# A sixth slot for the streamed expert weights, paid for by a smaller DMA scratch area, with the early load schedule and the output buffer's slot adjusted to match

A Trainium2 kernel in Tile, reviewed for correctness before it was run.

## The reference

~~~python
import jax, jax.numpy as jnp
from jax import lax
import numpy as np
D_MODEL = 2048
BATCH = 1
SEQ = 256
DEPTH = 1
POOL_WINDOWS = (2, 4, 8, 16)
N_POOL_GROUPS = len(POOL_WINDOWS)
POOL_WIDTH = D_MODEL // 2
POOL_GROUP = POOL_WIDTH // N_POOL_GROUPS
HEAD_DIM = 128
ATTN_WIDTH = D_MODEL // 2
ATTN_HEADS = ATTN_WIDTH // HEAD_DIM
MOBA_BLOCK = 256
MOBA_TOPK = 3
Q_CHUNK = 64
IN_PROJ_WIDTH = POOL_WIDTH + 3 * ATTN_WIDTH + 2 * D_MODEL
N_GROUPS = 4
EXPERTS_PER_GROUP = 4
N_EXPERTS = N_GROUPS * EXPERTS_PER_GROUP
EXPERT_TOPK = 2
D_EXPERT = D_MODEL // 2
RMS_EPS = 1e-6
NEG_INF = -1e30
kernel_name = "hybrid_pool_moba_hmoe_block"
def rms_norm(x, g):
    xf = x.astype(jnp.float32)
    y = xf * lax.rsqrt(jnp.mean(xf * xf, axis=-1, keepdims=True) + RMS_EPS)
    return (y * g.astype(jnp.float32)).astype(x.dtype)
def alibi_slopes(n_heads):
    return jnp.exp2(-8.0 * jnp.arange(1, n_heads + 1, dtype=jnp.float32) / n_heads)
def pool_mixer(u, w_pool, pool_scale):
    B, S, _ = u.shape
    ug = u.reshape(B, S, N_POOL_GROUPS, POOL_GROUP).astype(jnp.float32)
    cs = jnp.cumsum(ug, axis=1)
    t = jnp.arange(S)
    pooled = []
    for gi, w in enumerate(POOL_WINDOWS):
        c = cs[:, :, gi]
        c_prev = jnp.pad(c, ((0, 0), (w, 0), (0, 0)))[:, :S]
        cnt = jnp.minimum(t + 1, w).astype(jnp.float32)[None, :, None]
        pooled.append((c - c_prev) / cnt)
    pooled = jnp.stack(pooled, axis=2)
    mixed = (pooled - ug).astype(u.dtype)
    y = jnp.einsum('bsgc,gcd->bsgd', mixed, w_pool).reshape(B, S, POOL_WIDTH)
    return y * pool_scale
def moba_attention(q, k, v):
    B, S, H, Dh = q.shape
    s_pad = -(-S // MOBA_BLOCK) * MOBA_BLOCK
    pad = ((0, 0), (0, 0), (0, s_pad - S), (0, 0))
    qh = jnp.pad(q.transpose(0, 2, 1, 3), pad)
    kh = jnp.pad(k.transpose(0, 2, 1, 3), pad)
    vh = jnp.pad(v.transpose(0, 2, 1, 3), pad)
    nb = s_pad // MOBA_BLOCK
    topk = min(MOBA_TOPK, nb)
    kb = kh.reshape(B, H, nb, MOBA_BLOCK, Dh)
    vb = vh.reshape(B, H, nb, MOBA_BLOCK, Dh)
    kmean = jnp.mean(kb.astype(jnp.float32), axis=3)
    slopes = alibi_slopes(H)
    scale = HEAD_DIM ** -0.5
    nq = s_pad // Q_CHUNK
    qc = qh.reshape(B, H, nq, Q_CHUNK, Dh).transpose(2, 0, 1, 3, 4)
    b_ar = jnp.arange(B)[:, None, None, None]
    h_ar = jnp.arange(H)[None, :, None, None]
    blk_pos = jnp.arange(MOBA_BLOCK)
    def chunk(args):
        qi, ci = args
        t = ci * Q_CHUNK + jnp.arange(Q_CHUNK)
        own = (ci * Q_CHUNK) // MOBA_BLOCK
        gate = jnp.einsum('bhqd,bhnd->bhqn', qi.astype(jnp.float32), kmean)
        gate = jnp.where(jnp.arange(nb) < own, gate, NEG_INF)
        _, idx = lax.top_k(gate, topk)
        valid = idx < own
        kg = kb[b_ar, h_ar, idx]
        vg = vb[b_ar, h_ar, idx]
        s_sel = jnp.einsum('bhqd,bhqkcd->bhqkc', qi, kg).astype(jnp.float32) * scale
        pos_sel = idx[..., None] * MOBA_BLOCK + blk_pos
        dist_sel = (t[None, None, :, None, None] - pos_sel).astype(jnp.float32)
        s_sel = jnp.where(valid[..., None], s_sel - slopes[None, :, None, None, None] * dist_sel, NEG_INF)
        ko = lax.dynamic_index_in_dim(kb, own, axis=2, keepdims=False)
        vo = lax.dynamic_index_in_dim(vb, own, axis=2, keepdims=False)
        s_own = jnp.einsum('bhqd,bhcd->bhqc', qi, ko).astype(jnp.float32) * scale
        pos_own = own * MOBA_BLOCK + blk_pos
        dist_own = (t[:, None] - pos_own[None, :]).astype(jnp.float32)
        s_own = jnp.where((dist_own >= 0)[None, None], s_own - slopes[None, :, None, None] * dist_own[None, None], NEG_INF)
        scores = jnp.concatenate([s_sel.reshape(B, H, Q_CHUNK, topk * MOBA_BLOCK), s_own], axis=-1)
        p = jax.nn.softmax(scores, axis=-1).astype(v.dtype)
        p_sel = p[..., :topk * MOBA_BLOCK].reshape(B, H, Q_CHUNK, topk, MOBA_BLOCK)
        p_own = p[..., topk * MOBA_BLOCK:]
        return (jnp.einsum('bhqkc,bhqkcd->bhqd', p_sel, vg)
                + jnp.einsum('bhqc,bhcd->bhqd', p_own, vo))
    outs = lax.map(chunk, (qc, jnp.arange(nq, dtype=jnp.int32)))
    out = outs.transpose(1, 0, 3, 2, 4).reshape(B, s_pad, H * Dh)
    return out[:, :S]
def hier_moe(h, w_r_group, b_r_group, w_r_expert, b_r_expert, w_gate, w_up, w_down):
    hf = h.astype(jnp.float32)
    g_logits = hf @ w_r_group.astype(jnp.float32) + b_r_group.astype(jnp.float32)
    g_prob = jax.nn.softmax(g_logits, axis=-1)
    g_w, g_idx = lax.top_k(g_prob, 1)
    e_logits = jnp.einsum('bsd,gde->bsge', hf, w_r_expert.astype(jnp.float32)) + b_r_expert.astype(jnp.float32)
    e_logits = jnp.take_along_axis(e_logits, g_idx[..., None], axis=2)[:, :, 0]
    top_v, top_i = lax.top_k(e_logits, EXPERT_TOPK)
    top_w = jax.nn.softmax(top_v, axis=-1) * g_w
    flat_i = g_idx * EXPERTS_PER_GROUP + top_i
    combine = jnp.sum(jax.nn.one_hot(flat_i, N_EXPERTS, dtype=jnp.float32) * top_w[..., None], axis=-2)
    a = jnp.einsum('bsd,edf->bsef', h, w_gate)
    u = jnp.einsum('bsd,edf->bsef', h, w_up)
    hid = jax.nn.silu(a) * u * combine[..., None].astype(h.dtype)
    return jnp.einsum('bsef,efd->bsd', hid, w_down)
def setup_inputs(seed: int = 0) -> dict:
    key = jax.random.key(seed)
    ks = jax.random.split(key, 18)
    f32 = jnp.float32
    L = DEPTH
    def nrm(k, shape, scale):
        return jax.random.normal(k, shape, f32) * scale
    return {
        "x": nrm(ks[0], (BATCH, SEQ, D_MODEL), 1.0),
        "norm_mix": 1.0 + nrm(ks[1], (L, D_MODEL), 0.02),
        "w_in": nrm(ks[2], (L, D_MODEL, IN_PROJ_WIDTH), D_MODEL ** -0.5),
        "w_pool": nrm(ks[3], (L, N_POOL_GROUPS, POOL_GROUP, POOL_GROUP), POOL_GROUP ** -0.5),
        "pool_scale": 1.0 + nrm(ks[4], (L, POOL_WIDTH), 0.02),
        "w_branch_pool": nrm(ks[5], (L, POOL_WIDTH, D_MODEL), POOL_WIDTH ** -0.5),
        "w_branch_attn": nrm(ks[6], (L, ATTN_WIDTH, D_MODEL), ATTN_WIDTH ** -0.5),
        "w_out": nrm(ks[7], (L, D_MODEL, D_MODEL), D_MODEL ** -0.5),
        "norm_ffn": 1.0 + nrm(ks[8], (L, D_MODEL), 0.02),
        "w_r_group": nrm(ks[9], (L, D_MODEL, N_GROUPS), D_MODEL ** -0.5),
        "b_r_group": nrm(ks[10], (L, N_GROUPS), 0.01),
        "w_r_expert": nrm(ks[11], (L, N_GROUPS, D_MODEL, EXPERTS_PER_GROUP), D_MODEL ** -0.5),
        "b_r_expert": nrm(ks[12], (L, N_GROUPS, EXPERTS_PER_GROUP), 0.01),
        "w_gate": nrm(ks[13], (L, N_EXPERTS, D_MODEL, D_EXPERT), D_MODEL ** -0.5),
        "w_up": nrm(ks[14], (L, N_EXPERTS, D_MODEL, D_EXPERT), D_MODEL ** -0.5),
        "w_down": nrm(ks[15], (L, N_EXPERTS, D_EXPERT, D_MODEL), D_EXPERT ** -0.5),
        "norm_final": 1.0 + nrm(ks[16], (D_MODEL,), 0.02),
    }
def reference(x, norm_mix, w_in, w_pool, pool_scale, w_branch_pool, w_branch_attn, w_out,
              norm_ffn, w_r_group, b_r_group, w_r_expert, b_r_expert, w_gate, w_up, w_down,
              norm_final):
    B, S, _ = x.shape
    splits = [POOL_WIDTH, POOL_WIDTH + ATTN_WIDTH, POOL_WIDTH + 2 * ATTN_WIDTH,
              POOL_WIDTH + 3 * ATTN_WIDTH, POOL_WIDTH + 3 * ATTN_WIDTH + D_MODEL]
    for l in range(DEPTH):
        h = rms_norm(x, norm_mix[l])
        proj = h @ w_in[l]
        u_pool, q, k, v, gl_pool, gl_attn = jnp.split(proj, splits, axis=-1)
        y_pool = pool_mixer(u_pool, w_pool[l], pool_scale[l]) @ w_branch_pool[l]
        qh = q.reshape(B, S, ATTN_HEADS, HEAD_DIM)
        kh = k.reshape(B, S, ATTN_HEADS, HEAD_DIM)
        vh = v.reshape(B, S, ATTN_HEADS, HEAD_DIM)
        y_attn = moba_attention(qh, kh, vh) @ w_branch_attn[l]
        merged = jax.nn.sigmoid(gl_pool) * y_pool + jax.nn.sigmoid(gl_attn) * y_attn
        x = x + merged @ w_out[l]
        h = rms_norm(x, norm_ffn[l])
        x = x + hier_moe(h, w_r_group[l], b_r_group[l], w_r_expert[l], b_r_expert[l],
                         w_gate[l], w_up[l], w_down[l])
    return rms_norm(x, norm_final)
_drawn_inputs = setup_inputs
def setup_inputs(seed=0):
    import zlib
    import numpy as np
    out = dict(_drawn_inputs(seed))
    spreads = {}
    factors = {'norm_mix': 4.903,
     'pool_scale': 2.81,
     'norm_ffn': 7.661,
     'b_r_group': 27.344,
     'b_r_expert': 22.725,
     'norm_final': 24.525}
    for name, (base, spread) in spreads.items():
        noise = np.random.default_rng([zlib.crc32(name.encode()), seed]).standard_normal(out[name].shape)
        drawn = base * np.exp(spread * noise) if base else spread * noise
        out[name] = __import__('jax').numpy.asarray(drawn.astype(out[name].dtype))
    for name, factor in factors.items():
        out[name] = (out[name] * factor).astype(out[name].dtype)
    return out
~~~

## The kernel before

This version passed the check below.

~~~python
import math
from contextlib import ExitStack
import numpy as np
import concourse.bass as bass
import concourse.tile as tile
from concourse import mybir
from concourse._compat import with_exitstack
from concourse.bass import ds
F32 = mybir.dt.float32
F32R = mybir.dt.float32r
I32 = mybir.dt.int32
U32 = mybir.dt.uint32
BF16 = mybir.dt.bfloat16
AF = mybir.ActivationFunctionType
ALU = mybir.AluOpType
AX = mybir.AxisListType
PSUM = bass.MemoryType.PSUM
P = 128
D = 2048
S = 256
NT = S // P
KD = D // P
PW = 1024
HD = 128
NH = 8
NE = 16
NG = 4
DE = 1024
WINDOWS = (2, 4, 8, 16)
EPS = 1e-6
CAP = 64
NP = NE // 2
BIG = 1e30
KC = 4
CH = KC * 512
NRAW, NXW, NLW = 2, 5, 2
RW = 32
NBUSY = 40
NWARM = 18
@with_exitstack
def block_kernel(ctx, tc, A):
    nc = tc.nc
    out = A["out"]
    pe, act, dve, pool, sp = nc.tensor, nc.scalar, nc.vector, nc.gpsimd, nc.sync
    const = ctx.enter_context(tc.tile_pool(name="const", bufs=1))
    acc = const.tile([P, NT, D], F32, name="acc")
    ident = const.tile([P, P], F32, name="ident")
    tri = const.tile([P, 2, P], BF16, name="tri")
    iota = const.tile([P, CAP + 1], F32, name="iota")
    sel4 = const.tile([P, RW], F32, name="sel4")
    gmix = const.tile([P, KD], F32, name="gmix")
    gffn = const.tile([P, KD], F32, name="gffn")
    pscale = const.tile([P, 8], F32, name="pscale")
    br = const.tile([P, RW], F32, name="br")
    st = const.tile([P, 64], F32, name="st")
    halfc = const.tile([P, 2], F32, name="halfc")
    posm = const.tile([P, NT, NE], F32, name="posm")
    W = const.tile([P, NT, NE], F32, name="W")
    ovf = const.tile([P, 1], I32, name="ovf")
    gfin = const.tile([KD, P], F32, name="gfin")
    wraw = ctx.enter_context(tc.tile_pool(name="wraw", bufs=NRAW))
    ps = ctx.enter_context(tc.tile_pool(name="ps", bufs=2, space=PSUM))
    def pmm(shape=(P, 512), **k):
        return ps.tile(list(shape), F32, name="mm", bufs=4, **k)
    def ptp(shape=(P, 512)):
        return ps.tile(list(shape), F32, name="tp", bufs=2)
    def psc(shape=(P, 512)):
        return ps.tile(list(shape), F32, name="sc", bufs=2)
    act.dma_start(out=gmix, in_=A["norm_mix"])
    pool.memset(halfc, -0.5)
    def sum_eps(ssq, v):
        dve.tensor_reduce(v, ssq, AX.X, ALU.add)
        dve.tensor_scalar(v, v, 1.0 / D, EPS, ALU.mult, ALU.add)
    def rms(part, v0, rstd, k):
        v, y, z = (st[:, c + k:c + k + 1] for c in (40, 42, 44))
        pool.tensor_scalar(v, part, 1.0 / D, v0, ALU.mult, ALU.add)
        pool.tensor_tensor(y, v, halfc[:, 0:1], ALU.pow)
        pool.tensor_tensor(z, y, y, ALU.mult)
        pool.tensor_tensor(z, z, v, ALU.mult)
        pool.tensor_scalar(z, z, -0.5, 1.5, ALU.mult, ALU.add)
        pool.tensor_tensor(rstd, y, z, ALU.mult)
    d16 = [ctx.enter_context(tc.tile_pool(name=f"d16{i}", bufs=1, side="right")) for i in range(2)]
    dense = ctx.enter_context(ExitStack())
    dw, dn = (dense.enter_context(tc.tile_pool(name=n, bufs=2, side="right")) for n in ("dw", "dn"))
    astack = ExitStack()
    atp = astack.enter_context(tc.tile_pool(name="atp", bufs=2, side="right"))
    xstack = ExitStack()
    xp = xstack.enter_context(tc.tile_pool(name="xp", bufs=1))
    xp.tile([P, 24], F32, name="shift")
    xh = xp.tile([P, KD, S], F32R, name="xh")
    xl = xp.tile([P, KD, S], F32R, name="xl")
    dist = atp.tile([P, 384], F32, name="dist", bufs=1)
    warm = atp.tile([P, 256], BF16, name="warm", bufs=1)
    dve.memset(warm, 1.0)
    wps = psc((P, 256))
    for _ in range(NWARM):
        pe.matmul(wps, warm[:, 0:P], warm, start=True, stop=True)
    wr = dn.tile([P, KD, RW], F32, name="wr", bufs=1)
    def home(i, name, dtype, shape):
        return d16[i].tile(list(shape), dtype, name=name, tag="home", bufs=1)
    acts = [home(i, f"act{i}", F32, (P, 2, D)) for i in range(2)]
    def act8(i, a, b):
        return acts[i // 2][:, i % 2, 0:a * b].rearrange("p (a b) -> p a b", b=b)
    def t2(name, shape=(P, 512), dtype=F32):
        return dn.tile(list(shape), dtype, name=name, tag="t2", bufs=4)
    def split_raw(src, raw, parts, also=None):
        n = CH // parts
        for i in range(parts):
            c = slice(i * n, (i + 1) * n)
            sp.dma_start(out=raw[:, c], in_=src[:, c])
        res = []
        for h in range(2):
            wh = dw.tile([P, CH // 2], F32R, name="wh", bufs=2)
            wl = dw.tile([P, CH // 2], F32R, name="wl", bufs=2)
            m = min(n, CH // 2)
            for i in range(CH // 2 // m):
                c = slice(i * m, (i + 1) * m)
                o = slice(h * CH // 2 + i * m, h * CH // 2 + (i + 1) * m)
                act.copy(wh[:, c], raw[:, o])
                if also is not None:
                    also(2 * h + i)
                dve.tensor_tensor(wl[:, c], raw[:, o], wh[:, c].bitcast(F32), ALU.subtract)
            res.append((wh.rearrange("p (k n) -> p k n", n=512), wl.rearrange("p (k n) -> p k n", n=512)))
        return res
    def project(src, nchunk, stat, before=None, loaded=None, parts=1, after=None, also=None):
        res = [pmm() for _ in range(NT)]
        K = nchunk * KC
        for c in range(nchunk):
            if before is not None:
                before(c)
            if c % 2 == 0:
                raw = wraw.tile([P, 2 * CH], F32, name="raw")
            halves = split_raw(src[c], raw[:, c % 2 * CH:(c % 2 + 1) * CH], parts, also if c == 0 else None)
            if loaded is not None:
                loaded(c)
            def high(ki, t):
                k = c * KC + ki
                w = halves[ki // 2][0][:, ki % 2]
                pe.matmul(res[t], stat(0, k, t), w, start=(k == 0), stop=False)
                pe.matmul(res[t], stat(1, k, t), w, start=False, stop=False)
            def low(ki, t):
                k = c * KC + ki
                pe.matmul(res[t], stat(0, k, t), halves[ki // 2][1][:, ki % 2], start=False, stop=(k == K - 1))
            if after is not None and c == nchunk - 1:
                for t in range(NT):
                    for h in range(2):
                        for f in (high, low):
                            for ki in range(2):
                                f(2 * h + ki, t)
                    after(res, t)
            else:
                for h in range(2):
                    for f in (high, low):
                        for ki in range(2):
                            for t in range(NT):
                                f(2 * h + ki, t)
        return res
    rstd = st[:, 2:4]
    xt = [act8(1 + i, 8, S) for i in range(2)]
    def turned(k):
        return xt[k // 8][:, k % 8]
    def load_xt(c, eng, cuts):
        i = 0
        for j in cuts:
            eng.dma_start(out=xt[c // 2][:, 4 * c % 8 + i:4 * c % 8 + j], in_=A["x_t"][c, :, i:j])
            i = j
    def split_x(c, ks=range(4)):
        for k in (4 * c + i for i in ks):
            act.activation(xh[:, k], turned(k), AF.Copy, scale=gmix[:, k:k + 1])
            dve.scalar_tensor_tensor(xl[:, k], turned(k), gmix[:, k:k + 1], xh[:, k].bitcast(F32),
                                     op0=ALU.mult, op1=ALU.subtract)
    def x_first(c):
        if c == 0:
            load_xt(0, act, (1, 2, 4))
    def x_next(c):
        if c + 1 < 4:
            load_xt(c + 1, sp, (4,))
            split_x(c + 1)
    def rows(c):
        if c < NT:
            sp.dma_start(out=acc[:, c], in_=A["x"][c])
    def row_norm():
        for t in range(NT):
            for c in range(4):
                junk = t2("junk")
                act.activation(junk, acc[:, t, c * 512:(c + 1) * 512], AF.Square,
                               accum_out=st[:, 8 + 4 * t + c:9 + 4 * t + c])
            sum_eps(st[:, 8 + 4 * t:11 + 4 * t], st[:, 48 + t:49 + t])
            rms(st[:, 11 + 4 * t:12 + 4 * t], st[:, 48 + t:49 + t], rstd[:, t:t + 1], t)
    def xstat(part, k, t):
        return (xl if part else xh)[:, k, t * P:(t + 1) * P]
    win = A["w_in"]
    def in_block(nb, **kw):
        return project([win[nb, c] for c in range(4)], 4, xstat, **kw)
    band = act8(3, 4, 384)
    u = act8(0, NT, PW)
    r0 = in_block(0, before=x_first, loaded=x_next, parts=4, also=lambda i: split_x(0, (i,)))
    r1 = in_block(1, loaded=rows)
    row_norm()
    for b, r in enumerate((r0, r1)):
        for t in range(NT):
            act.activation(u[:, t, b * 512:(b + 1) * 512], r[t], AF.Copy, scale=rstd[:, t:t + 1])
    wpool = act8(1, 8, 256)
    def tables(c):
        if c == 0:
            sp.dma_start(out=ident, in_=A["c_ident"])
            sp.dma_start(out=pscale, in_=A["pool_scale"])
            sp.dma_start(out=wpool, in_=A["w_pool"].rearrange("p g k n -> p (g k) n"))
            sp.dma_start(out=band, in_=A["c_band"])
        if c == 2:
            sp.dma_start(out=dist, in_=A["c_dist"])
            sp.dma_start(out=iota, in_=A["c_iota"])
            trif = t2("trif", (P, 2, P))
            sp.dma_start(out=trif, in_=A["c_tri"])
            pool.tensor_copy(tri, trif)
            sp.dma_start(out=sel4, in_=A["c_sel"])
            sp.dma_start(out=gffn, in_=A["norm_ffn"])
            sp.dma_start(out=gfin, in_=A["norm_final"])
            sp.dma_start(out=wr, in_=A["w_r"])
            sp.dma_start(out=br, in_=A["b_r"].partition_broadcast(P))
    yph = xp.tile([P, 8, S], F32R, name="yph")
    ypl = xp.tile([P, 8, S], F32R, name="ypl")
    def pooled(g):
        mx = t2("mx", (P, 2, S))
        for j in range(2):
            c = 2 * g + j
            pm = psc((P, S))
            pe.matmul(pm, u[:, 0, c * P:(c + 1) * P], band[:, g, 0:256], start=True, stop=False)
            pe.matmul(pm[:, P:S], u[:, 1, c * P:(c + 1) * P], band[:, g, 256:384], start=False, stop=True)
            act.copy(mx[:, j], pm)
        for j in range(2):
            c = 2 * g + j
            pm = psc((P, S))
            for kk in range(2):
                pe.matmul(pm, wpool[:, 2 * g + kk, j * P:(j + 1) * P], mx[:, kk], start=(kk == 0), stop=(kk == 1))
            act.activation(yph[:, c], pm, AF.Copy, scale=pscale[:, c:c + 1])
            dve.scalar_tensor_tensor(ypl[:, c], pm, pscale[:, c:c + 1], yph[:, c].bitcast(F32),
                                     op0=ALU.mult, op1=ALU.subtract)
    kT = act8(2, NH, S)
    v = act8(3, NT, PW)
    for dst, b0 in ((kT, 4), (None, 2)):
        for b in range(2):
            r = in_block(b0 + b, loaded=tables if b0 + b == 4 else None)
            if b0 + b == 4:
                for g in range(4):
                    pooled(g)
            if b0 == 2 and b == 0:
                dst = qT = act8(1, NH, S)
            elif b0 == 2:
                dst = qT
            for t in range(NT):
                tmp = t2("qk")
                act.activation(tmp, r[t], AF.Copy, scale=rstd[:, t:t + 1])
                tp = ptp((P, 4, P))
                for h in range(4):
                    pe.transpose(tp[:, h], tmp[:, h * P:(h + 1) * P], ident)
                dve.tensor_copy(dst[:, 4 * b:4 * b + 4, t * P:(t + 1) * P], tp)
    for b in range(2):
        r = in_block(6 + b)
        for t in range(NT):
            act.activation(v[:, t, b * 512:(b + 1) * 512], r[t], AF.Copy, scale=rstd[:, t:t + 1])
    oh = xp.tile([P, NH, S], F32R, name="oh")
    ol = xp.tile([P, NH, S], F32R, name="ol")
    scale = HD ** -0.5
    for h in range(NH):
        slope = 2.0 ** (-8.0 * (h + 1) / NH)
        sc = psc((P, 384))
        pe.matmul(sc[:, 0:P], qT[:, h, 0:P], kT[:, h, 0:P], start=True, stop=True)
        pe.matmul(sc[:, P:384], qT[:, h, P:S], kT[:, h, :], start=True, stop=True)
        a = atp.tile([P, 384], F32, name="att", bufs=3)
        dve.scalar_tensor_tensor(a, dist, -slope / scale, sc, op0=ALU.mult, op1=ALU.add)
        sm = atp.tile([P, 8], F32, name="sm", bufs=4)
        dve.tensor_reduce(sm[:, 0:1], a[:, 0:P], AX.X, ALU.max)
        dve.tensor_reduce(sm[:, 1:2], a[:, P:384], AX.X, ALU.max)
        dve.tensor_scalar(sm[:, 2:4], sm[:, 0:2], -scale, None, ALU.mult)
        act.activation(a[:, 0:P], a[:, 0:P], AF.Exp, bias=sm[:, 2:3], scale=scale, accum_out=sm[:, 4:5])
        act.activation(a[:, P:384], a[:, P:384], AF.Exp, bias=sm[:, 3:4], scale=scale, accum_out=sm[:, 5:6])
        dve.reciprocal(sm[:, 6:8], sm[:, 4:6])
        dve.tensor_scalar(a[:, 0:P], a[:, 0:P], sm[:, 6:7], None, ALU.mult)
        dve.tensor_scalar(a[:, P:384], a[:, P:384], sm[:, 7:8], None, ALU.mult)
        tp = ptp((P, 384))
        pe.transpose(tp[:, 0:P], a[:, 0:P], ident)
        pe.transpose(tp[:, P:S], a[:, P:S], ident)
        pe.transpose(tp[:, S:384], a[:, S:384], ident)
        pt = atp.tile([P, 384], F32, name="pt", bufs=2)
        act.copy(pt, tp)
        po = psc((P, S))
        pe.matmul(po, v[:, 0, h * HD:(h + 1) * HD], pt[:, 0:S], start=True, stop=False)
        pe.matmul(po[:, P:S], v[:, 1, h * HD:(h + 1) * HD], pt[:, S:384], start=False, stop=True)
        act.copy(oh[:, h], po)
        dve.tensor_tensor(ol[:, h], po, oh[:, h].bitcast(F32), ALU.subtract)
    astack.close()
    pool.tensor_tensor(wr, wr, gffn.unsqueeze(2).to_broadcast([P, KD, RW]), ALU.mult)
    mT2 = [home(i, f"mT{i}", F32R, (P, 2, 2, KC, S)) for i in range(2)]
    mT = [mT2[j // 2][:, j % 2] for j in range(4)]
    for j in range(4):
        gates = []
        for b0 in (8, 12):
            r = in_block(b0 + j)
            gs = []
            for t in range(NT):
                g_ = t2("gate")
                act.activation(g_, r[t], AF.Sigmoid, scale=rstd[:, t:t + 1])
                gs.append(g_)
            gates.append(gs)
        for bi, (wb, (hi, lo)) in enumerate(((A["w_bp"], (yph, ypl)), (A["w_ba"], (oh, ol)))):
            r = project([wb[j, c] for c in range(2)], 2,
                        lambda part, k, t: (lo if part else hi)[:, k, t * P:(t + 1) * P])
            for t in range(NT):
                dve.tensor_tensor(gates[bi][t], gates[bi][t], r[t], ALU.mult)
        for t in range(NT):
            dve.tensor_tensor(gates[0][t], gates[0][t], gates[1][t], ALU.add)
        for c in range(2):
            tp = ptp((P, 2, S))
            for i in range(2):
                for t in range(NT):
                    pe.transpose(tp[:, i, t * P:(t + 1) * P],
                                 gates[0][t][:, (2 * c + i) * P:(2 * c + i + 1) * P], ident)
            hi, lo = (mT[j][:, p_, 2 * c:2 * c + 2] for p_ in range(2))
            act.copy(hi, tp)
            dve.tensor_tensor(lo, tp, hi.bitcast(F32), ALU.subtract)
    xstack.close()
    moe = ctx.enter_context(ExitStack())
    w2p = moe.enter_context(tc.tile_pool(name="w2p", bufs=NXW, reuse_waits="tile"))
    W3 = ["w30", "w31"]
    ring = ["w2"] * NXW + ["w30"] + ["raw"] * NRAW + ["w31"]
    pools = {"w2": w2p, "raw": wraw}
    names = iter(["w2"] * NXW + ["w4", "w30", "raw", "raw", "w31", "w5"] + ring * 40)
    def slot(names):
        nm = next(names)
        if nm in W3:
            return home(W3.index(nm), nm, F32, (P, 2, CH))
        return pools[nm].tile([P, 2, CH], F32, name=nm)
    def order(get):
        for fh in range(2):
            for m in ("w_gate", "w_up"):
                for c in range(4):
                    yield get(m, fh, c)
        for nb in range(4):
            for c in range(2):
                yield get("w_down", nb, c)
    class Stream:
        def __init__(self, srcs, names, halved=0):
            self.srcs, self.names, self.halved, self.ready, self.n = list(srcs), names, halved, [], 0
        def load(self, count, eng=sp):
            for _ in range(count):
                t_, src = slot(self.names), self.srcs[self.n]
                self.n += 1
                n = 1 if self.n <= len(self.srcs) - self.halved else 2
                for h in range(n):
                    c = slice(h * CH // n, (h + 1) * CH // n)
                    eng.dma_start(out=t_[:, :, c], in_=src[..., c])
                self.ready.append(t_.rearrange("p e (k n) -> p e k n", k=KC))
        def take(self):
            if not self.ready:
                self.load(1)
            return self.ready.pop(0)
    main = Stream((s_ for p_ in range(NP) for s_ in order(lambda m, i, c: A[m][p_, i, c])), names, halved=1)
    r2 = st[:, 4:6]
    rt = moe.enter_context(tc.tile_pool(name="rt", bufs=1))
    L = rt.tile([P, NT, RW], F32, name="L")
    gm = rt.tile([P, NT, 8], F32, name="gm")
    gi = rt.tile([P, NT, 8], U32, name="gi")
    em = rt.tile([P, NT, NE], F32, name="em")
    e8 = rt.tile([P, NT, 8], F32, name="e8")
    ei = rt.tile([P, NT, 8], U32, name="ei")
    fi = rt.tile([P, NT, 4], F32, name="fi")
    sel = rt.tile([P, NT, 4], F32, name="sel")
    ex = rt.tile([P, NT, 4], F32, name="ex")
    sm = rt.tile([P, 8, NT], F32, name="rsm")
    M = rt.tile([P, NT, NE], BF16, name="M")
    lgs = dn.tile([P, NT, P], F32, name="lgs", bufs=1)
    def residual(res, t, nb):
        a = acc[:, t, nb * 512:(nb + 1) * 512]
        dve.tensor_tensor(a, a, res[t], ALU.add)
        junk = t2("junk")
        act.activation(junk, a, AF.Square, accum_out=st[:, 8 + 4 * t + nb:9 + 4 * t + nb])
        if nb == 2:
            sum_eps(st[:, 8 + 4 * t:11 + 4 * t], st[:, 48 + t:49 + t])
        if nb == 3:
            rms(st[:, 11 + 4 * t:12 + 4 * t], st[:, 48 + t:49 + t], r2[:, t:t + 1], t)
    def turn(t, nb):
        a = acc[:, t, nb * 512:(nb + 1) * 512]
        tp = ptp((P, 4, P))
        x2 = t2("x2", (P, 4, P))
        for i in range(4):
            pe.transpose(tp[:, i], a[:, i * P:(i + 1) * P], ident)
        act.copy(x2[:, 0:2], tp[:, 0:2])
        (dve.tensor_copy if nb == 3 else act.copy)(x2[:, 2:4], tp[:, 2:4])
        lg = psc((P, P))
        for i in range(4):
            pe.matmul(lg[i * RW:(i + 1) * RW], wr[:, 4 * nb + i], x2[:, i], start=True, stop=True)
        if nb == 0:
            dve.tensor_copy(lgs[:, t], lg)
        else:
            dve.tensor_tensor(lgs[:, t], lgs[:, t], lg, ALU.add)
    def logits(t):
        lgp = ptp((P, RW))
        pe.matmul(lgp, lgs[:, t], sel4, start=True, stop=True)
        dve.scalar_tensor_tensor(L[:, t], lgp, r2[:, t:t + 1], br, op0=ALU.mult, op1=ALU.add)
    def route(t):
        dve.max(gm[:, t], L[:, t, 0:8])
        dve.max_index(gi[:, t], gm[:, t], L[:, t, 0:8])
        dve.tensor_copy(fi[:, t, 0:1], gi[:, t, 0:1])
        dve.tensor_scalar(sel[:, t], iota[:, 0:4], fi[:, t, 0:1], -BIG, ALU.not_equal, ALU.mult)
        dve.tensor_tensor(em[:, t].rearrange("p (g e) -> p g e", e=4),
                          L[:, t, 8:24].rearrange("p (g e) -> p g e", e=4),
                          sel[:, t].unsqueeze(2).to_broadcast([P, 4, 4]), ALU.add)
        dve.max(e8[:, t], em[:, t])
        dve.max_index(ei[:, t], e8[:, t], em[:, t])
        dve.tensor_copy(fi[:, t, 1:3], ei[:, t, 0:2])
        dve.tensor_scalar(M[:, t], iota[:, 0:NE], fi[:, t, 1:2], None, ALU.is_equal)
        dve.scalar_tensor_tensor(M[:, t], iota[:, 0:NE], fi[:, t, 2:3], M[:, t], op0=ALU.is_equal, op1=ALU.add)
    def place(t):
        pp = psc((P, 512))
        for i in range(t + 1):
            pe.matmul(pp[:, 0:NE], tri[:, 0 if i == t else 1], M[:, i], start=(i == 0), stop=(i == t))
        dve.tensor_tensor(posm[:, t], pp[:, 0:NE], M[:, t], ALU.mult)
    w4stack = ExitStack()
    pools["w4"] = w4stack.enter_context(tc.tile_pool(name="w4", bufs=1, reuse_waits="tile"))
    busy = rt.tile([P, 256], BF16, name="busy")
    spare = []
    sums = [[f() for _ in range(NT)] for f in (psc, ptp, pmm, pmm)]
    early = {2: 2, 4: 1, 6: 1, 8: 1, 10: 1, 12: 1}
    for n in range(16):
        j, nb = n // 4, n % 4
        if n % 2 == 0:
            raw = wraw.tile([P, 2 * CH], F32, name="raw")
        halves = split_raw(A["w_out"][nb, j], raw[:, n % 2 * CH:(n % 2 + 1) * CH], 1)
        if n % 2 == 1:
            main.load(early.get(n - 1, 0))
        def product(part, low, ki, t):
            pe.matmul(sums[nb][t], mT[j][:, part, ki, t * P:(t + 1) * P], halves[ki // 2][low][:, ki % 2],
                      start=(j == 0 and ki == 0 and not (part or low)), stop=(j == 3 and ki == 3 and low == 1))
        def products(h, t):
            for part, low in ((0, 0), (1, 0), (0, 1)):
                for ki in (2 * h, 2 * h + 1):
                    product(part, low, ki, t)
        if n < 15:
            for h in range(2):
                if n < 14:
                    for ki in (2 * h, 2 * h + 1):
                        for t in range(NT):
                            product(0, 0, ki, t)
                            product(1, 0, ki, t)
                    for ki in (2 * h, 2 * h + 1):
                        for t in range(NT):
                            product(0, 1, ki, t)
                else:
                    for t in range(NT):
                        products(h, t)
                        turn(t, h)
            if j == 3:
                for t in range(NT):
                    residual(sums[nb], t, nb)
        else:
            for t in range(NT):
                for h in range(2):
                    products(h, t)
                    if t == 0:
                        turn(h, 2)
                residual(sums[nb], t, nb)
                turn(t, nb)
                logits(t)
                if t == 0:
                    act.copy(busy, acc[:, 0, 3 * 512:3 * 512 + 256])
                    spare.append(sums[nb][0])
    for f in (route, place):
        for t in range(NT):
            f(t)
    dense.close()
    main.load(3)
    mp = moe.enter_context(tc.tile_pool(name="mp", bufs=2, side="right", reuse_waits="tile"))
    w5stack = ExitStack()
    pools["w5"] = w5stack.enter_context(tc.tile_pool(name="w5", bufs=1, side="right", reuse_waits="tile"))
    main.load(1)
    def combine():
        dve.tensor_scalar(sm[:, 0], gm[:, :, 0], -1.0, None, ALU.mult)
        dve.tensor_tensor(sm[:, 2], e8[:, :, 1], e8[:, :, 0], ALU.subtract)
        for t in range(NT):
            act.activation(ex[:, t], L[:, t, 0:4], AF.Exp, bias=sm[:, 0, t:t + 1], accum_out=sm[:, 1, t:t + 1])
        act.activation(sm[:, 3], sm[:, 2], AF.Exp)
        dve.scalar_tensor_tensor(sm[:, 4], sm[:, 3], 1.0, sm[:, 1], op0=ALU.add, op1=ALU.mult)
        dve.reciprocal(sm[:, 5], sm[:, 4])
        dve.tensor_tensor(sm[:, 6], sm[:, 5], sm[:, 3], ALU.mult)
        for t in range(NT):
            dve.tensor_scalar(W[:, t], iota[:, 0:NE], fi[:, t, 1:2], sm[:, 5, t:t + 1], ALU.is_equal, ALU.mult)
            dve.tensor_scalar(em[:, t], iota[:, 0:NE], fi[:, t, 2:3], sm[:, 6, t:t + 1], ALU.is_equal, ALU.mult)
        dve.tensor_tensor(W, W, em, ALU.add)
        cnt = ptp((P, 512))
        for t in range(NT):
            pe.matmul(cnt[:, 0:NE], tri[:, 1], M[:, t], start=(t == 0), stop=(t == NT - 1))
        dve.tensor_reduce(sm[:, 7, 0:1], cnt[:, 0:NE], AX.X, ALU.max)
        dve.tensor_copy(ovf, sm[:, 7, 0:1])
    mp2 = None
    h2 = []
    def keep():
        w5stack.close()
        p_ = moe.enter_context(tc.tile_pool(name="h2p", bufs=1, side="right", reuse_waits="tile"))
        for t in range(NT):
            h2.append(p_.tile([P, D], F32, name=f"h2{t}"))
            for c in range(2):
                act.activation(h2[t][:, c * 1024:(c + 1) * 1024], acc[:, t, c * 1024:(c + 1) * 1024], AF.Copy,
                               scale=r2[:, t:t + 1])
    def experts(stream, pcol, wcols, base, first=False, done=None, ends=None):
        nonlocal mp2
        G = mp.tile([P, NT, P], F32, name="G", bufs=1)
        for t in range(NT):
            pc = pcol(t)
            if base:
                pcb = mp.tile([P, 2], F32, name="pcb", bufs=2)
                dve.tensor_scalar(pcb, pc, -float(base), None, ALU.add)
                pc = pcb
            dve.tensor_tensor(G[:, t].rearrange("p (e s) -> p e s", e=2),
                              iota[:, 1:].unsqueeze(1).to_broadcast([P, 2, CAP]),
                              pc.unsqueeze(2).to_broadcast([P, 2, CAP]), ALU.is_equal)
        xg = mp.tile([P, KD, P], F32, name="xg", bufs=1)
        Gs = G
        if first:
            Gs = mp.tile([P, NT, P], F32, name="scat", bufs=1)
            for t in range(NT):
                dve.tensor_scalar(Gs[:, t], G[:, t], r2[:, t:t + 1], None, ALU.mult)
        def tokens(t, k):
            return acc[:, t, k * P:(k + 1) * P] if first else h2[t][:, k * P:(k + 1) * P]
        def gather(g):
            tp = ptp((P, 2, P))
            for t in range(NT):
                for i in range(2):
                    k = 2 * g + i
                    pe.matmul(tp[:, i], tokens(t, k), Gs[:, t], start=(t == 0 and i == 0),
                              stop=(t == NT - 1 and i == 1))
            dve.tensor_tensor(xg[:, 2 * g:2 * g + 2], tp,
                              gffn[:, 2 * g:2 * g + 2].unsqueeze(2).to_broadcast([P, 2, P]), ALU.mult)
        def mac(dst, lhs, k0, first, last, meanwhile=None):
            ws = stream.take()
            for ki in range(KC):
                if meanwhile is not None and ki % 2 == 0:
                    meanwhile((k0 + ki) // 2)
                for e in range(2):
                    pe.matmul(dst[e * CAP:(e + 1) * CAP], lhs[:, k0 + ki, e * CAP:(e + 1) * CAP], ws[:, e, ki],
                              start=(first and ki == 0), stop=(last and ki == KC - 1))
        def gather_next(g):
            for n in ((1,), (), (2, 3), (4,), (5,), (6,), (7,), ())[g]:
                gather(n)
        gather(0)
        for fh in range(2):
            pa, pu = pmm(), pmm()
            for dst in (pa, pu):
                for c in range(4):
                    mac(dst, xg, 4 * c, c == 0, c == 3, gather_next if fh == 0 and dst is pa else None)
                    if first and fh == 0 and dst is pa and c == 0:
                        for _ in range(NBUSY):
                            pe.matmul(spare[0][:, 0:256], tri[:, 0], busy, start=True, stop=True)
                if fh == 0 and dst is pa:
                    if first:
                        combine()
                    sct = ptp((P, 512))
                    for t in range(NT):
                        pe.transpose(sct[:, t * P:(t + 1) * P], G[:, t], ident)
                    sc = mp.tile([P, NT, P], F32R, name="scat", bufs=1)
                    act.copy(sc, sct[:, 0:S].rearrange("p (t n) -> p t n", t=NT))
                    wp_ = ptp((P, 512))
                    for t in range(NT):
                        pe.matmul(wp_[:, 0:2], G[:, t], wcols(t), start=(t == 0), stop=(t == NT - 1))
                    wsl = mp.tile([P, 1], F32, name="wsl")
                    act.copy(wsl[0:CAP], wp_[0:CAP, 0:1])
                    act.copy(wsl[CAP:P], wp_[CAP:P, 1:2])
                if fh == 1 and dst is pa and first:
                    keep()
            if mp2 is None:
                w4stack.close()
                mp2 = moe.enter_context(tc.tile_pool(name="mp2", bufs=1, reuse_waits="tile"))
            if fh == 0:
                hT = mp2.tile([P, 8, P], F32, name="hT")
            sg = mp2.tile([P, 512], F32, name="sg")
            act.activation(sg, pa, AF.Sigmoid)
            dve.tensor_tensor(sg, sg, pa, ALU.mult)
            dve.tensor_tensor(sg, sg, pu, ALU.mult)
            tp = ptp((P, 4, P))
            for i in range(4):
                pe.transpose(tp[:, i], sg[:, i * P:(i + 1) * P], ident)
            act.copy(hT[:, 4 * fh:4 * fh + 4], tp)
        for nb in range(4):
            if ends is not None and nb == 0:
                for t in range(NT):
                    ends.append(pmm())
                    pe.matmul(ends[t], ident, acc[:, t, 1536:], start=True, stop=False)
            py = pmm()
            end = ends is not None and nb == 3
            for c in range(2):
                mac(py, hT, 4 * c, c == 0, c == 1)
            if end:
                yh, yl = (mp2.tile([P, 512], F32R, name="y", bufs=2) for _ in range(2))
                act.activation(yh, py, AF.Copy, scale=wsl[:, 0:1])
                dve.scalar_tensor_tensor(yl, py, wsl[:, 0:1], yh.bitcast(F32), op0=ALU.mult, op1=ALU.subtract)
                for y in (yh, yl):
                    for t in range(NT):
                        pe.matmul(ends[t], sc[:, t], y, start=False, stop=(y is yl))
                for t in range(NT):
                    done(t, nb, ends[t])
                return
            y = mp2.tile([P, 512], F32, name="y", bufs=2)
            act.activation(y, py, AF.Copy, scale=wsl[:, 0:1])
            for t in range(NT):
                pt = psc()
                pe.matmul(pt, sc[:, t].bitcast(F32), y, start=True, stop=True)
                a = acc[:, t, nb * 512:(nb + 1) * 512]
                dve.tensor_tensor(a, a, pt, ALU.add)
                if done is not None:
                    done(t, nb, a)
    def pair(p_, **kw):
        experts(main, lambda t: posm[:, t, 2 * p_:2 * p_ + 2], lambda t: W[:, t, 2 * p_:2 * p_ + 2],
                0, p_ == 0, **kw)
    r3 = st[:, 6:8]
    part = [st[:, 20 + i:21 + i + 4 * (NT - 1):4] for i in range(4)]
    def broad(o):
        for nb in range(4):
            gb = ptp()
            for i in range(4):
                k = 4 * nb + i
                pe.matmul(gb[:, i * P:(i + 1) * P], ident[0:KD, k:k + 1].to_broadcast([KD, P]), gfin, start=True, stop=True)
            act.copy(o[:, 0, nb * 512:(nb + 1) * 512], gb)
    def block(o, nb, sums):
        c = slice(nb * 512, (nb + 1) * 512)
        for t in range(NT):
            junk = mp2.tile([P, 512], F32, name="sg")
            act.activation(junk, sums[t], AF.Square, accum_out=st[:, 20 + 4 * t + nb:21 + 4 * t + nb])
        for t in (1, 0):
            dve.tensor_tensor(o[:, t, c], sums[t], o[:, 0, c], ALU.mult)
        if nb == 2:
            dve.tensor_tensor(st[:, 50:52], part[0], part[1], ALU.add)
            dve.tensor_tensor(st[:, 50:52], st[:, 50:52], part[2], ALU.add)
            dve.tensor_scalar(st[:, 50:52], st[:, 50:52], 1.0 / D, EPS, ALU.mult, ALU.add)
    def finish(o):
        v, y, z = (st[:, c:c + 2] for c in (40, 42, 44))
        dve.scalar_tensor_tensor(v, part[3], 1.0 / D, st[:, 50:52], op0=ALU.mult, op1=ALU.add)
        pool.tensor_tensor(y, v, halfc, ALU.pow)
        dve.tensor_tensor(z, y, y, ALU.mult)
        dve.scalar_tensor_tensor(z, z, -0.5, v, op0=ALU.mult, op1=ALU.mult)
        dve.scalar_tensor_tensor(r3, z, 1.5, y, op0=ALU.add, op1=ALU.mult)
        for t in range(NT):
            for c0, c1 in ((0, 512), (512, 1024), (1024, 2048)) if t == 0 else ((0, 1024), (1024, 2048)):
                a = o[:, t, c0:c1]
                if t == 1 and c0 == 0:
                    act.activation(a, a, AF.Copy, scale=r3[:, t:t + 1])
                else:
                    dve.tensor_scalar(a, a, r3[:, t:t + 1], None, ALU.mult)
                sp.dma_start(out=out[t, :, c0:c1], in_=a)
    for p_ in range(NP - 1):
        pair(p_)
    ends, sums = [], []
    o = slot(names)
    broad(o)
    def done(t, nb, a):
        sums.append(a)
        if t == NT - 1:
            block(o, nb, sums[-NT:])
    pair(NP - 1, done=done, ends=ends)
    finish(o)
    for t in range(NT):
        act.copy(acc[:, t, 1536:], ends[t])
    nmax = nc.values_load(ovf[0:1, 0:1], min_val=0, max_val=S)
    with tc.If(nmax > CAP):
        with tc.For_i(0, NP, 1) as i:
            pc2 = mp.tile([P, NT, 2], F32, name="pc2", bufs=1)
            wc2 = mp.tile([P, NT, 2], F32, name="wc2", bufs=1)
            for t in range(NT):
                dve.tensor_copy(pc2[:, t], posm[:, t, ds(i * 2, 2)])
                dve.tensor_copy(wc2[:, t], W[:, t, ds(i * 2, 2)])
            for base in range(CAP, S, CAP):
                srcs = order(lambda m, a, c: A[m][ds(i, 1), a, c])
                experts(Stream(srcs, iter(W3 * 12)), lambda t: pc2[:, t], lambda t: wc2[:, t], base)
        o = slot(iter(W3))
        broad(o)
        for nb in range(4):
            block(o, nb, [acc[:, t, nb * 512:(nb + 1) * 512] for t in range(NT)])
        finish(o)
    moe.close()
def _constants():
    c = {}
    c["c_ident"] = np.eye(P, dtype=np.float32)
    tri = np.zeros((P, 2, P), np.float32)
    tri[:, 0] = np.triu(np.ones((P, P), np.float32))
    tri[:, 1] = 1.0
    c["c_tri"] = tri
    c["c_iota"] = np.tile(np.arange(CAP + 1, dtype=np.float32), (P, 1))
    c["c_sel"] = np.tile(np.eye(RW, dtype=np.float32), (P // RW, 1))
    t = np.arange(S)
    d = (t[:, None] - t[None, :]).astype(np.float32)
    d[d < 0] = BIG
    c["c_dist"] = np.concatenate([d[:P, :P], d[P:, :]], axis=1)
    band = np.zeros((P, 4, 384), np.float32)
    for g, w in enumerate(WINDOWS):
        m = np.zeros((S, S), np.float32)
        for q in range(S):
            lo = max(0, q - w + 1)
            m[lo:q + 1, q] = np.float32(1.0) / np.float32(min(q + 1, w))
            m[q, q] -= np.float32(1.0)
        band[:, g, 0:256] = m[:P, :]
        band[:, g, 256:384] = m[P:, P:]
    c["c_band"] = band
    return c
def _layout(i):
    a = {k: np.asarray(v) for k, v in i.items()}
    o = {}
    def blocks(w, k, n):
        return np.ascontiguousarray(w.reshape(k // KC, KC, P, n, 512).transpose(3, 0, 2, 1, 4)).reshape(n, k // KC, P, CH)
    def eblocks(w, k, n):
        e = w.shape[0]
        return np.ascontiguousarray(w.reshape(e // 2, 2, k // KC, KC, P, n, 512).transpose(0, 5, 2, 4, 1, 3, 6)).reshape(
            e // 2, n, k // KC, P, 2, CH)
    o["x"] = a["x"].reshape(NT, P, D)
    o["x_t"] = np.ascontiguousarray(o["x"].reshape(S, 4, 4, P).transpose(1, 3, 2, 0))
    o["w_in"] = blocks(a["w_in"][0], KD, 16)
    o["w_bp"] = blocks(a["w_branch_pool"][0], 8, 4)
    o["w_ba"] = blocks(a["w_branch_attn"][0], 8, 4)
    o["w_out"] = blocks(a["w_out"][0], KD, 4)
    o["w_gate"] = eblocks(a["w_gate"][0], KD, 2)
    o["w_up"] = eblocks(a["w_up"][0], KD, 2)
    o["w_down"] = eblocks(a["w_down"][0], 8, 4)
    o["w_pool"] = np.ascontiguousarray(a["w_pool"][0].reshape(4, 2, P, 256).transpose(2, 0, 1, 3))
    for n, src in (("norm_mix", "norm_mix"), ("norm_ffn", "norm_ffn"), ("pool_scale", "pool_scale")):
        o[n] = np.ascontiguousarray(a[src][0].reshape(-1, P).T)
    wr = np.zeros((D, RW), np.float32)
    wr[:, 0:4] = a["w_r_group"][0]
    wr[:, 8:24] = a["w_r_expert"][0].transpose(1, 0, 2).reshape(D, NE)
    o["w_r"] = np.ascontiguousarray(wr.reshape(KD, P, RW).transpose(1, 0, 2))
    br = np.zeros(RW, np.float32)
    br[0:4] = a["b_r_group"][0]
    br[4:8] = -3e38
    br[8:24] = a["b_r_expert"][0].reshape(NE)
    o["b_r"] = br
    o["norm_final"] = a["norm_final"].reshape(KD, P)
    o.update(_constants())
    return {k: np.ascontiguousarray(v) for k, v in o.items()}
def kernel(**inputs):
    import concourse.bacc as bacc
    from concourse.bass_utils import run_bass_kernel_spmd
    arrays = _layout(inputs)
    nc = bacc.Bacc("TRN2", target_bir_lowering=False, num_devices=1)
    aps, feed = {}, {}
    for name, a in arrays.items():
        feed[f"in_{name}"] = a
        aps[name] = nc.dram_tensor(f"in_{name}", a.shape, mybir.dt.from_np(a.dtype), kind="ExternalInput").ap()
    aps["out"] = nc.dram_tensor("out_0", (NT, P, D), F32, kind="ExternalOutput").ap()
    with tile.TileContext(nc) as tc:
        block_kernel(tc, aps)
    r = run_bass_kernel_spmd(nc, [feed], core_ids=[0])
    return r.results[0]["out_0"].reshape(1, S, D)
~~~

## The change

The change deepens the prefetch of the expert weights by giving the `w2` ring six 16 KiB buffers instead of five. The space comes from cutting the DMA descriptor scratch to 512 bytes, because every DMA in the kernel is issued from the sync or scalar queue. One more weight tile is loaded during the output projection, and the output staging tile `o` is taken from the `w2` pool by name, so that it does not depend on the position in the name ring.

~~~diff
--- before.py
+++ after.py
@@ -32,9 +32,9 @@
 NP = NE // 2
 BIG = 1e30
 KC = 4
 CH = KC * 512
-NRAW, NXW, NLW = 2, 5, 2
+NRAW, NXW, NLW = 2, 6, 2
 RW = 32
 NBUSY = 40
 NWARM = 18
 @with_exitstack
@@ -420,9 +420,9 @@
     pools["w4"] = w4stack.enter_context(tc.tile_pool(name="w4", bufs=1, reuse_waits="tile"))
     busy = rt.tile([P, 256], BF16, name="busy")
     spare = []
     sums = [[f() for _ in range(NT)] for f in (psc, ptp, pmm, pmm)]
-    early = {2: 2, 4: 1, 6: 1, 8: 1, 10: 1, 12: 1}
+    early = {2: 3, 4: 1, 6: 1, 8: 1, 10: 1, 12: 1}
     for n in range(16):
         j, nb = n // 4, n % 4
         if n % 2 == 0:
             raw = wraw.tile([P, 2 * CH], F32, name="raw")
@@ -648,9 +648,9 @@
                 sp.dma_start(out=out[t, :, c0:c1], in_=a)
     for p_ in range(NP - 1):
         pair(p_)
     ends, sums = [], []
-    o = slot(names)
+    o = w2p.tile([P, 2, CH], F32, name="w2")
     broad(o)
     def done(t, nb, a):
         sums.append(a)
         if t == NT - 1:
@@ -736,9 +736,9 @@
 def kernel(**inputs):
     import concourse.bacc as bacc
     from concourse.bass_utils import run_bass_kernel_spmd
     arrays = _layout(inputs)
-    nc = bacc.Bacc("TRN2", target_bir_lowering=False, num_devices=1)
+    nc = bacc.Bacc("TRN2", target_bir_lowering=False, num_devices=1, dynamic_dma_scratch_size=512)
     aps, feed = {}, {}
     for name, a in arrays.items():
         feed[f"in_{name}"] = a
         aps[name] = nc.dram_tensor(f"in_{name}", a.shape, mybir.dt.from_np(a.dtype), kind="ExternalInput").ap()
~~~

## The check

The check is the build for the chip, then a run in the instruction-level simulator with its race detector on. The run must end, and the outputs must be finite and agree with the reference within bounds. The ways it can end:

A. it passes
B. a data race: two accesses to the same memory (SBUF, PSUM or DRAM) that nothing orders, a PSUM bank conflict among them
C. a semaphore race: a wait that different increments can meet, or an increment or clear that is not ordered with a wait and can change what the wait sees
D. deadlock or hang: instructions wait on each other for ever, whether the build finds the cycle, the simulator stops, or the run times out
E. NaN or inf turns up in an output or on the way
F. wrong values: finite, but they differ from the reference by more than the check allows
G. a read of memory that was never written or still holds another tile's data, or an access out of bounds
H. the build refuses the kernel: no space, an operand or instruction that the hardware rules do not allow, or a check of the builder such as low-precision accumulation
I. the chip stops the program with an error

## The review, before the run

No arithmetic changes. What can break is SBUF space, the name sequence against pool lifetimes, slot order, and the scratch setting.

**Space, per partition, in 32-byte units.**
- `const` is about 19200 bytes and `wraw` is 2 × 16384, so the left side starts at 51968.
- The tightest moment is the output projection. `w2p` is now 6 × 16384 = 98304, `rt` about 1376 and `w4` 16384, which brings the left side to 168032.
- On the right, `d16` is 32768, `dw` 16384 and `dn` 2048 + 8192 + 1024 = 11264, or 60416 together.
- The sum is 228448. The Trainium skill's SBUF page gives 224 KiB active less the descriptor scratch. With 512 bytes of scratch that is 228864, so about 416 bytes remain.
- The old version had 212064 of about 212,800, or about 750 spare, which agrees with it having built. A few small builder constants still fit; a 1024-byte scratch would not.
- After `dense.close()`, `mp` (about 10432) and `w5` (16384) replace `dw` and `dn`, for a total near 227616. `h2p` is exactly 16384 in place of `w5`. `mp2` (10240) fits where `w4` was.

**Scratch.** The skill's DMA page says that SWDGE, issued from GpSimd, keeps descriptor rings in SBUF and HWDGE does not. Every `dma_start` here is on `sp` or `act`, including the `ds(i, 1)` loads in the overflow loop. `pool` only computes. Nothing should need the rings, unless the builder enforces a minimum size.

**Name sequence.**
- `early` now sums to 3+1+1+1+1+1 = 8: six `w2`, then `w4` at n=11 and `w30` at n=13, the same iterations as before.
- `w30` follows `mT0`, last read at n=7.
- `main.load(3)` takes `raw`, `raw`, `w31` after the projection's last use of `mT1`. `main.load(1)` takes `w5` once its pool exists.
- `w4` is tile 6, consumed in the first `pu` (takes 4–7), before `w4stack.close()`.
- `w5` is tile 11, consumed at c=3 of `pa` with fh=1. `keep()` closes that pool right after that loop. This is the last take before the close, and it is legal.

**Ring and slot deadlock.** Tile 12 is the first ring `w2`, and the first `w2` tile was consumed at take 0. The ring has ten names. Each reuse follows the earlier tile's matmuls in program order, so no load waits on later work.

**Output tile.**
- After seven pairs 168 tiles are loaded, 156 from the ring, and 156 mod 10 = 6. `slot(names)` would therefore have returned `w30`, a single-slot home that the last pair also needs.
- `o = w2p.tile([P, 2, CH], F32, name="w2")` avoids that without consuming a name. Elsewhere a shared `name` shares slots (`scat`, `sg`, `y`), so this adds no new tag.
- Its first write in `broad(o)` needs one of the last six `w2` tiles of pair 6 released. All of those are read by PE earlier in the code.
- While `o` is held, five slots serve the last pair's two runs of six `w2` loads. The sixth load waits only on an earlier take.

**Reuse of old memory.** `w2p` covers the closed `xp`, and `w4` covers part of the closed `atp`. All their readers precede in code order, and Tile derives the waits. The three loads at n=3 sit in `sp` behind finished phases only.

**Unchanged and safe.** PSUM tags and counts, accumulation flags, `G`/`scat` reuse, `acc` updates, routing, and the overflow path with its `W3` slots are untouched. `o` keeps shape [P, 2, 2048], so `o[:, t, c]` stays in bounds. `broad(o)` fills `o[:, 0]` before `block` reads it, and `for t in (1, 0)` reads it before overwriting it.

**Least trusted place:** `dynamic_dma_scratch_size=512`, for a possible minimum in the builder, together with the 416-byte margin.

Chances: A 0.81, B 0.02, C 0.01, D 0.03, E 0.01, F 0.01, G 0.02, H 0.08, I 0.01.

Forecast: A

## The result

The version passed the check.

## An earlier try

An earlier version of this change deadlocked:

~~~text
DeadlockException: Deadlock detected!
Tile w30_7014 (needed by I-7015, InstDMACopy from kernel.py::350) is waiting for a slot of tag 'home' of pool 'd160' (bufs=1); all of that tag's slots are held by w30_6821.
Tile mm_7098 (needed by I-7101, InstMatmult from kernel.py::539) is waiting for a slot of tag 'mm' (without tag= or offset=, a tile's tag is its name) of pool 'ps' (bufs=4); all of that tag's slots are held by mm_7002, mm_7003, mm_7094, mm_7096.
Tile raw_7169 (needed by I-7170, InstDMACopy from kernel.py::350) is waiting for a slot of tag 'raw' (without tag= or offset=, a tile's tag is its name) of pool 'wraw' (bufs=2); all of that tag's slots are held by raw_7024, raw_7034.
If the tiles on a line above must be live at the same time, raise bufs= for their tag or give some of them another tag.
  line 747, in kernel: with tile.TileContext(nc) as tc:
~~~

From that version to this one:

~~~diff
--- before.py
+++ after.py
@@ -57,6 +57,7 @@
     posm = const.tile([P, NT, NE], F32, name="posm")
     W = const.tile([P, NT, NE], F32, name="W")
     ovf = const.tile([P, 1], I32, name="ovf")
+    gfin = const.tile([KD, P], F32, name="gfin")
     wraw = ctx.enter_context(tc.tile_pool(name="wraw", bufs=NRAW))
     ps = ctx.enter_context(tc.tile_pool(name="ps", bufs=2, space=PSUM))
     def pmm(shape=(P, 512), **k):
@@ -214,6 +215,7 @@
             pool.tensor_copy(tri, trif)
             sp.dma_start(out=sel4, in_=A["c_sel"])
             sp.dma_start(out=gffn, in_=A["norm_ffn"])
+            sp.dma_start(out=gfin, in_=A["norm_final"])
             sp.dma_start(out=wr, in_=A["w_r"])
             sp.dma_start(out=br, in_=A["b_r"].partition_broadcast(P))
     yph = xp.tile([P, 8, S], F32R, name="yph")
@@ -491,7 +493,6 @@
         dve.tensor_reduce(sm[:, 7, 0:1], cnt[:, 0:NE], AX.X, ALU.max)
         dve.tensor_copy(ovf, sm[:, 7, 0:1])
     mp2 = None
-    gf = []
     h2 = []
     def keep():
         w5stack.close()
@@ -569,8 +570,6 @@
             if mp2 is None:
                 w4stack.close()
                 mp2 = moe.enter_context(tc.tile_pool(name="mp2", bufs=1, reuse_waits="tile"))
-                gf.append(mp2.tile([KD, P], F32, name="gfin"))
-                sp.dma_start(out=gf[0], in_=A["norm_final"])
             if fh == 0:
                 hT = mp2.tile([P, 8, P], F32, name="hT")
             sg = mp2.tile([P, 512], F32, name="sg")
@@ -619,7 +618,7 @@
             gb = ptp()
             for i in range(4):
                 k = 4 * nb + i
-                pe.matmul(gb[:, i * P:(i + 1) * P], ident[0:KD, k:k + 1].to_broadcast([KD, P]), gf[0], start=True, stop=True)
+                pe.matmul(gb[:, i * P:(i + 1) * P], ident[0:KD, k:k + 1].to_broadcast([KD, P]), gfin, start=True, stop=True)
             act.copy(o[:, 0, nb * 512:(nb + 1) * 512], gb)
     def block(o, nb, sums):
         c = slice(nb * 512, (nb + 1) * 512)
@@ -650,7 +649,7 @@
     for p_ in range(NP - 1):
         pair(p_)
     ends, sums = [], []
-    o = slot(names)
+    o = w2p.tile([P, 2, CH], F32, name="w2")
     broad(o)
     def done(t, nb, a):
         sums.append(a)
@@ -738,7 +737,7 @@
     import concourse.bacc as bacc
     from concourse.bass_utils import run_bass_kernel_spmd
     arrays = _layout(inputs)
-    nc = bacc.Bacc("TRN2", target_bir_lowering=False, num_devices=1, dynamic_dma_scratch_size=1024)
+    nc = bacc.Bacc("TRN2", target_bir_lowering=False, num_devices=1, dynamic_dma_scratch_size=512)
     aps, feed = {}, {}
     for name, a in arrays.items():
         feed[f"in_{name}"] = a
~~~

## Which parts matter

Each of these was run through the same check:

- the change without its part at lines 424 to 424 (from `early = {2: 2, 4: 1, 6: 1, 8: 1, 10: 1, 12: 1}`) of the kernel before: passed the check
- the change without its part at lines 652 to 652 (from `o = slot(names)`) of the kernel before: deadlocked ("DeadlockException: Deadlock detected! / Tile w30_7014 (needed by I-7015, InstDMACopy from kernel.py::352) is waiting for a slot of tag 'home' of pool 'd160' (bufs=1); all of that tag's slots are held by w30_6821. / Tile mm_7098 (needed by I-7101, InstMatmult from kernel.py::540) is waiting for a slot of tag 'mm' (without tag= or offset=, a tile's tag is its name) of pool 'ps' (bufs=4); all of that tag's slots are held by mm_7002, mm_7003, mm_7094, mm_7096.")

## Why

**The output tile.** This place is settled by runs. `order` yields 24 tiles per pair, so seven pairs use 168 names. The first 12 are `["w2"] * NXW` plus six, which leaves 156 from a ring of ten. The next name is at index 6, `w30`. With `NXW` at 5 the count was 157 mod 9 = 4, a `w2`, so `o = slot(names)` was harmless in the kernel before.

The earlier try, and the run that kept that line, both report `w30_7014` waiting for `home` of `d160`, held by `w30_6821`. Tiles and instructions appear to share one numbering.
- The tile `o` at 6821, `broad(o)` and the first half of the last pair together take 181 numbers. This puts `pa` and `pu` of `fh` = 1 at `mm_7002` and `mm_7003`.
- Each `mac` of this `pa` takes ten numbers: a tile, a DMA and eight matmuls. The loads are then 7004, 7014, 7024 and 7034, so `w30_7014` is the pair's tenth load.
- `ends` lands on 7094 and 7096, and `py` on 7098 with its first matmul at I-7101.
- `raw_7169` is the first `w_down` load of `nb` = 2.

In code order the holder `o` comes first, the waiting load second, inside `pair(NP - 1, done=done, ends=ends)`, and the holder's last reads third, in `finish(o)`. The load needs `o` released. `finish(o)` needs sums that depend on that load. The `mm` and `raw` lines follow from this: `pa` cannot finish, so its bank and the two `raw` tiles are never freed.

With `o = w2p.tile([P, 2, CH], F32, name="w2")` no name is consumed and the last pair starts at `w30`. The tool text says a tile's tag is its name, so `o` takes one of six `w2` slots. Every earlier `w2` tile has its matmuls before `o` in the code. While `o` is held, five slots serve two runs of six loads. The sixth load waits for a tile whose matmuls come earlier.

**Space, per partition, by count.** During the output projection the left side holds 168032 bytes and the right side 60416, together 228448. From 224 KiB less 512 bytes, 416 remain. A scratch of 1024 with `gfin` in `const` would be 96 bytes over. The default 16 KiB, as the Trainium skill's SBUF page gives it, would be about 15,500 over. Neither was run. The earlier try had 1024 but kept `gfin` in `mp2`, so moving `gfin` and halving the scratch cancel.

**Early loads.** The eight loads are three at `n` = 3 and one each at 5, 7, 9, 11 and 13. This keeps `w4` at `n` = 11 and `w30` at `n` = 13. The run with `early` left at `{2: 2, ...}` also passed, so the extra load is not needed for correctness.

**Pool lifetimes.** `w4` is the seventh tile, taken in the first `pu`, before `w4stack.close()`. `w5` is the twelfth, the last `mac` of `pa` at `fh` = 1, and `keep()` closes its pool after that loop. Another name before `w5` would move its take past the close; this was not run.

**What is not settled.** `NXW` and the scratch size were not varied alone in this version. The new `o` line was not run with `gfin` still in `mp2`; the runs show that line to be needed, not that it would have been enough there. Nothing shows whether the inputs enter `with tc.If(nmax > CAP):`, so that path is known only to build.

## On a chip

The pass shows that the build and the simulator accept 512 bytes of descriptor scratch, but no run on a chip is shown. The Trainium skill's DMA page says that only DMAs issued from GpSimd keep descriptor rings in SBUF, and the code issues all of its DMAs from `sp` or `act`, which gives no reason to expect trouble. Whether the deeper ring saves time is also not shown.

## The review in hindsight

The forecast was right. The deciding step was the name count: "156 mod 10 = 6. `slot(names)` would therefore have returned `w30`, a single-slot home that the last pair also needs." The run with that part left out deadlocked on exactly that slot. The review then closed the replacement by counting five remaining slots against the last pair's two runs of six loads.

The space sum was the other real risk, and its figures hold up when recounted. Its remark that "a 1024-byte scratch would not" fit agrees with the count of 96 bytes over, though no run tested it.

It named the scratch setting as the least trusted place, because a minimum in the builder could not be read from the code. The pass closed that for the build. The reading that a shared name shares slots was inferred from other tiles, and the tool text confirms it.

No real flaw stands out.

## What to carry to other kernels

When a buffer count changes the length of a ring of names, recount every place that draws one name from the ring, above all a tile that lives across many later draws. Here the length going from nine to ten moved a long-lived tile from the `w2` tag, with five slots before and six after, to a one-slot tag that later loads needed, and the build deadlocked. Take such a tile from a pool with spare slots by name, then check that the slots left still let each load wait only on reads that come earlier in the code.
